# A change to a kernel

A Trainium2 kernel in raw Bass. Each change is traced through the code before it is run; then its result is given, and at the end why.

## The inputs

From the reference program:

~~~python
D_MODEL = 1024
BATCH = 1
SEQ = 512
DEPTH = 2
CHUNK = 64
N_A_LAYERS = DEPTH // 2
N_B_LAYERS = DEPTH - N_A_LAYERS
GMLP_BLOCK = 128
GMLP_WIDTH = D_MODEL
GMLP_GROUPS = 8
GMLP_GROUP_DIM = GMLP_WIDTH // GMLP_GROUPS
ATTN_HEADS = 16
HEAD_DIM = D_MODEL // ATTN_HEADS
LEFT_CHUNKS = 8
BAND_CHUNKS = LEFT_CHUNKS + 1
BAND = BAND_CHUNKS * CHUNK
REL_CLIP = 256
FFN_HIDDEN = 4 * D_MODEL
RMS_EPS = 1e-6
LN_EPS = 1e-5
NEG_INF = -1e30
DEPTH_2 = 1
Q_BLOCK = 128
ROPE_THETA = 10000.0
EPS = 1e-6
GN_EPS = 1e-5
NEG_BIG = -1e30
A_HEADS = 8
A_HEAD_DIM = 64
IDX_HEADS = 8
IDX_DIM = 64
TOPK_MAX = 256
A_WIDTH = A_HEADS * A_HEAD_DIM
R_HEADS = 4
R_QK_DIM = 128
R_V_DIM = 256
R_WIDTH = R_HEADS * R_V_DIM
D_FF = 2816
PLE_DIM = 256
IN_WIDTH = sum(IN_SPLITS)
_drawn_inputs = setup_inputs
def setup_inputs(seed=0):
    out = dict(first_inputs(seed))
    for name, value in second_inputs(seed + 1).items():
        if name != "x":
            out[name + "_2"] = value
    return out
def setup_inputs(seed=0):
    import zlib
    import numpy as np
    out = dict(_drawn_inputs(seed))
    spreads = {}
    factors = {'a_ln_b': 6.324,
     'ffn1_norm_2': 8.0,
     'mix_norm_2': 4.918,
     'ret_gn_2': 8.0,
     'ffn2_norm_2': 8.0,
     'ple_norm_2': 64.0,
     'p_2': 3.166,
     'w_ple_gate_2': 4.689,
     'w_ple_proj_2': 3.167}
    for name, (base, spread) in spreads.items():
        noise = np.random.default_rng([zlib.crc32(name.encode()), seed]).standard_normal(out[name].shape)
        drawn = base * np.exp(spread * noise) if base else spread * noise
        out[name] = __import__('jax').numpy.asarray(drawn.astype(out[name].dtype))
    for name, factor in factors.items():
        out[name] = (out[name] * factor).astype(out[name].dtype)
    return out
~~~

## The kernel

This version passes the check below. Parts that the changes do not touch are left out, as marked.

~~~python
from contextlib import ExitStack, contextmanager
import concourse.bass as bass
from concourse import mybir
F32 = mybir.dt.float32
F32R = mybir.dt.float32r
I32 = mybir.dt.int32
ALU = mybir.AluOpType
ACT = mybir.ActivationFunctionType
AX = mybir.AxisListType.X
P = 128
SEQ = 512
D = 1024
DT = D // P
TT = SEQ // P
SLOTS = 4
UNIT = DT * P
CH = 64
HD = 64
FFN_A = 4096 // P
FFN_B = 2816 // P
NEG = -1e30
TAKEN = -3e38
TWO_PI = 6.283185307179586
TWO_PI_1 = 6.28125
TWO_PI_2 = 507.0 / 2 ** 18
TWO_PI_3 = TWO_PI - TWO_PI_1 - TWO_PI_2
PI_DOWN = 3.1415925
ROUND = 12582912.0
(G_MIX0, G_MIX0_OUT, G_FFN0, G_FFN0_OUT, G_MIX1, G_MIX1_OUT, G_FFN1, G_FFN1_OUT, G_KV,
 G_B_FFN1, G_B_MIX, G_B_FFN2, G_B_PLE, G_B_FINAL, G_RET) = range(15)
C_EPS6, C_EPS5, C_INV64, C_SIGN64, C_INV128, C_SIGN128 = range(6)
# ... lines 32 to 38 stand in the diff
FIRST = {name: sum(n for _, n in PRODUCTS[:k]) for k, (name, _) in enumerate(PRODUCTS)}
UNITS = sum(n for _, n in PRODUCTS)
def weight_plan():
    full = UNIT
    last = groups_of(FFN_B)[-1] * P
# ... lines 44 to 51 left out
class Count:
    def __init__(self, sem, n=0):
        self.sem, self.n, self.terms = sem, n, []
    def now(self, back=0):
        value = self.n - back
        for i, per in self.terms:
            if per:
                value = i * per + value
        return value
    def next(self, k=1):
        self.n += k
        return self.now()
@contextmanager
def loop(eng, times, counts):
    counts = [(c, per) for c, per in counts if per]
    starts = [c.n for c, _ in counts]
    with eng.Fori(0, times) as i:
        for c, per in counts:
            c.terms.append((i, per))
        yield i
    for (c, per), start in zip(counts, starts):
        assert c.n - start == per, (c.sem, c.n - start, per)
        c.terms.pop()
        c.n = start + times * per
def program(nc, xT, weights, gains, cols, lng, lnb, bs, wsT, rel, pos, ident_d, decay, pT, out):
    with ExitStack() as ctx:
        def at(name, kb, shape, dt=F32):
            return nc.alloc_sbuf_tensor_at(name, shape, dt, offset=16512 + int(kb * 1024))
        H = at("H", 0, [P, DT, SEQ])
        M = at("M", 16, [P, DT, SEQ])
        VT = at("VT", 16, [P, TT, D])
# ... lines 83 to 89 stand in the diff
        LNB = at("LNB", 68, [P, D])
        BS = at("BS", 72, [P, DT, P])
        WST = at("WST", 76, [P, DT, P])
        AQIQ = at("AQIQ", 64, [P, 8, SEQ])
        AK = at("AK", 80, [P, SEQ])
        IK = at("IK", 82, [P, SEQ])
        AVW = at("AVW", 84, [P, TT, P])
        SC = at("SC", 86, [P, 1280])
        MK = at("MK", 91, [P, 1280])
        DECAY = at("DECAY", 64, [P, 4, SEQ])
        YN = at("YN", 72, [P, TT, 256])
        RAW = at("RAW", 96, [P, SLOTS, UNIT])
# ... lines 102 to 107 stand in the diff
        PRAW = at("PRAW", 152, [P, 2, SEQ])
        R2 = at("R2", 160, [P, DT, SEQ])
        YAH = at("YAH", 160, [P, 4, SEQ], F32R)
        YAL = at("YAL", 168, [P, 4, SEQ], F32R)
        T = at("T", 176, [P, 4, SEQ])
        SS = at("SS", 184, [P, SEQ])
        RI = at("RI", 186, [P, SEQ])
        PB = at("PB", 188, [P, 3, SEQ])
        PTB = at("PTB", 194, [P, 2, SEQ])
        ROT = at("ROT", 188, [P, 4, SEQ])
        VP = at("VP", 198, [P, 2, TT, P])
        KR = at("KR", 198, [P, SEQ])
        POS = at("POS", 200, [P, SEQ], I32)
        IDENT = at("IDENT", 202, [P, P])
# ... lines 122 to 125 left out
        NM = at("NM", 203.625, [P, 4])
        SUM = at("SUM", 203.6875, [P, 4])
        REC = at("REC", 203.75, [P, 4])
        TOP = at("TOP", 203.8125, [P, 8])
        BN = at("BN", 204, [P, TT, 2, 6])
        MV = at("MV", 204.25, [P, TT, 2])
        SD = at("SD", 204.3125, [P, 4])
        RSD = at("RSD", 204.375, [P, 4])
        QP, KP = T[:, 0:2, :], T[:, 2:4, :]
        COS64, SIN64, COS128, SIN128 = (ROT[:, n, :] for n in range(4))
        PS = ctx.enter_context(nc.psum_tensor("PS", [P, 8, SEQ], F32))
        def sem(name):
            return ctx.enter_context(nc.semaphore(name))
        landed = [sem(f"weights_landed{n}") for n in range(SLOTS)]
        high_split = sem("weights_high_split")
        weights_split = sem("weights_split")
        units_done = sem("units_done")
# ... lines 143 to 149 stand in the diff
        h_ready = sem("hidden_parts_ready")
        residual = sem("residual_ready")
        sq_ready = sem("squares_ready")
        ss_ready = sem("square_sum_ready")
        xh_ready = sem("high_ready")
        stat_ready = sem("stat_ready")
        root_ready = sem("root_ready")
        ri_ready = sem("rinv_ready")
        to_act, act_out = sem("to_act"), sem("act_out")
        dve_self, act_self = sem("dve_self"), sem("act_self")
        v_normed, gate_done, gate_read = sem("v_normed"), sem("gate_done"), sem("gate_read")
        staged, s_done, s_read = sem("heads_staged"), sem("scores_done"), sem("scores_read")
        max_done, exp_done, p_ready = sem("max_done"), sem("exp_done"), sem("probs_ready")
        t_done, pt_ready, pv_done = sem("probs_transposed"), sem("probs_t_ready"), sem("pv_done")
        oh_ready = sem("att_high_ready")
# ... lines 165 to 171 left out
        def col(c):
            return COL[:, c:c + 1]
        def n_of(t):
            return P * (t + 1)
# ... lines 176 to 229 left out
        def _(pe):
# ... lines 231 to 235 left out
            st, sr, pr, pt = Count(staged), Count(s_read), Count(p_ready), Count(pt_ready)
            def product(tiles, xh, xl, ready=None):
                slot = split.n % SLOTS
                pe.wait_ge(weights_split, split.next())
                pe.wait_ge(evacuated, bank.next())
                for k in range(tiles):
# ... lines 242 to 252 stand in the diff
                for k in range(deepest):
                    if k == deepest - 1 and before_last:
                        before_last()
                    for s, (tiles, xh, xl, ready) in enumerate(units):
                        slot = (first + s) % SLOTS
                        kk = k - (deepest - tiles)
                        if k == 0:
                            pe.wait_ge(weights_split, split.next())
                            pe.wait_ge(evacuated, bank.next())
                        if kk < 0:
                            continue
# ... lines 264 to 273 stand in the diff
                if ready is not None:
                    together(*[(DT, xh, xl, ready)] * 3, before_last=before_last)
                    for s in range(5):
                        product(DT, xh, xl)
                else:
                    with loop(pe, 2, [(split, 4), (bank, 4)]):
                        for s in range(4):
                            product(DT, xh, xl)
# ... lines 282 to 309 left out
            def stat(token_major=False):
                pe.wait_ge(ss_ready, ss.next(DT))
                if token_major:
                    for j in range(TT):
                        nc.tensor.matmul(PS[:, 5, j:j + 1], SS[:, j * P:j * P + P], ONES[:, 0:1],
                                         start=True, stop=True)
                nc.tensor.matmul(PS[:, 4, :], ONES[:], SS[:], start=True, stop=True).then_inc(stat_ready, 1)
            def ffn(tiles, gated):
                sizes = groups_of(tiles)
                ups = 2 if gated else 1
                def group(size, first=False):
                    if first:
                        together(*[(DT, XH, XL, xr)] * 3, before_last=stat)
                        product(DT, XH, XL)
                    with loop(pe, size * ups // 4 - first, [(split, 4), (bank, 4)]):
                        for s in range(4):
                            product(DT, XH, XL)
                    hr.next(size)
                    together(*[(size, HH, HL, hr)] * 2)
                    for s in range(6):
                        product(size, HH, HL)
                per = 8 * ups + 8
                group(DT, first=True)
# ... lines 333 to 382 stand in the diff
            products_token_major(xr, lambda: stat(token_major=True))
            products(XH, XL)
            pe.wait_ge(in_gmlp, 64)
            pe.wait_ge(v_normed, 1)
            for g in range(DT):
# ... lines 388 to 392 left out
                last.then_inc(gate_done, 1)
            xr.next(DT)
            products(XH, XL, xr)
            stat()
            xr.next(DT)
            ffn(FFN_A, False)
# ... lines 399 to 410 stand in the diff
            stat()
            xr.next(DT)
            ffn(FFN_B, True)
# ... lines 414 to 422 left out
            for n in range(32):
# ... lines 424 to 426 left out
                r = slice(h % 2 * HD, h % 2 * HD + HD)
                nc.tensor.matmul(PS[:, 4 + n % 4, 0:n_of(t)], AQIQ[r, 4 + h // 2, t * P:t * P + P],
# ... lines 429 to 435 stand in the diff
                for k in range(TT):
                    nc.tensor.matmul(PS[:, 4 + k, 0:SEQ - k * P], KR[:, k * P:k * P + P],
                                     R1[:, bass.ds(2 * h, 1), k * P:SEQ], start=True, stop=True).then_inc(ret_s, 1)
                for t in range(TT):
                    pe.wait_ge(ret_p, sp_.next())
                    for k in range(t + 1):
                        last = nc.tensor.matmul(PS[:, t, 0:256], T[:, k, (t - k) * P:(t - k + 1) * P],
# ... lines 443 to 473 left out
        def _(act):
# ... lines 475 to 483 left out
            def passed():
                act.sem_inc(act_go, 1)
            def square(src):
                if sq.n >= 2:
                    act.wait_ge(ss_ready, sq.now(back=1))
                S.activation(T[:, sq.n % 2, :], src, ACT.Square).then_inc(sq_ready, 1)
                sq.next()
            def pre_norm(gs, free, ready):
                for t in range(DT):
                    act.wait_ge(ready.sem, ready.next())
                    square(H[:, t, :])
                    if t == 0:
# ... lines 496 to 506 stand in the diff
                    S.activation(RT[:, 0:4], PS[:, 5, 0:4], ACT.Sqrt, bias=col(C_EPS6), scale=1.0 / D)\
                     .then_inc(root_ready, 1)
                S.activation(RI[:], PS[:, 4, :], ACT.Sqrt, bias=col(C_EPS6), scale=1.0 / D).then_inc(root_ready, 1)
            def ffn(first, tiles, gated):
                sizes = groups_of(tiles)
                ev.n = SLOTS + first
                def up_plain(n):
                    with loop(act, n // 4, [(ev, 4), (me, 4)]) as i:
                        for s in range(4):
                            act.wait_ge(evacuated, ev.next())
                            S.activation(T[:, 1, :], T[:, 0, :], ACT.Square).then_inc(act_self, 1)
                            act.wait_ge(act_self, me.next())
                            passed()
                            S.activation(HH[:, bass.ds(i * 4 + s, 1), :], T[:, 1:2, :], ACT.Copy)\
                             .then_inc(act_out, 1)
                def up_gated(n):
                    with loop(act, n // 2, [(ev, 4), (ta, 2)]) as i:
                        for s in range(2):
                            act.wait_ge(evacuated, ev.next())
                            S.activation(T[:, 1, :], T[:, 0, :], ACT.Silu).then_inc(act_out, 1)
                            ev.next()
                            act.wait_ge(to_act, ta.next())
                            passed()
                            S.activation(HH[:, bass.ds(i * 2 + s, 1), :], T[:, 2:3, :], ACT.Copy)\
                             .then_inc(act_out, 1)
                up, ups = (up_gated, 2) if gated else (up_plain, 1)
                with loop(act, len(sizes) - 1, [(ev, DT * ups + DT), (ta, DT if gated else 0),
                                                (me, 0 if gated else DT)]):
# ... lines 535 to 568 stand in the diff
                square(H[:, t, :])
                S.activation(XH[:, t, :], H[:, t, :], ACT.Copy, scale=gain(G_MIX0, t)).then_inc(xh_ready, 1)
            stat(token_major=True)
            for j in range(2 * TT):
                act.wait_ge(evacuated, ev.next())
# ... lines 574 to 585 left out
            pre_norm([(G_FFN0, XH)], FIRST["ffn_a0"], hn)
            stat()
            ffn(FIRST["ffn_a0"], FFN_A, False)
            branch_squares(FIRST["att_v"] - DT)
# ... lines 590 to 620 stand in the diff
            def swap_halves(half):
                for b in range(0, P, half):
                    o = b + half if b // half % 2 == 0 else b - half
                    last = S.activation(T[o:o + half, 1, :], T[b:b + half, 0, :], ACT.Copy)
                last.then_inc(act_out, 1)
# ... lines 626 to 640 left out
            with loop(act, 2, [(ev, 4)]):
                for s in range(4):
                    act.wait_ge(evacuated, ev.next())
                    swap_halves(64)
            act.wait_ge(evacuated, FIRST["ret_gate"] + SLOTS)
            def stage_q(i):
# ... lines 647 to 653 stand in the diff
            with loop(act, 4, [(mv, 1), (cp, 2)]) as h:
                S.activation(KR[:], R1[:, bass.ds(2 * h + 1, 1), :], ACT.Copy).then_inc(ret_k, 1)
                act.wait_ge(ret_mv, mv.next())
                S.activation(SD[:], MV[:, :, 1], ACT.Sqrt, bias=col(C_EPS5)).then_inc(ret_sd, 1)
# ... lines 658 to 694 left out
        def _(dve):
# ... lines 696 to 702 left out
            def link(ins):
                ins.then_inc(dve_self, 1)
                dve.wait_ge(dve_self, me.next())
            def passed():
                dve.sem_inc(dve_go, 1)
            def unit():
                slot = done.n % SLOTS
                dve.wait_ge(units_done, done.next())
                return PS[:, slot, :]
# ... lines 712 to 737 left out
            def post_and_pre(g_out, gs):
                for t in range(DT + 1):
                    if t < DT:
                        z = T[:, 2 + t % 2, :]
                        link(V.tensor_tensor(z, M[:, t, :], RI[:], ALU.mult))
                        V.scalar_tensor_tensor(H[:, t, :], z, gain(g_out, t), H[:, t, :],
# ... lines 744 to 750 stand in the diff
                        V.tensor_tensor(M[:, t, :], src, M[:, t, :], ALU.add).then_inc(evacuated, 1)
# ... lines 752 to 757 stand in the diff
                    dve.wait_ge(act_out, ao.next())
                    f = bass.ds(i * n + s, 1)
                    V.tensor_tensor(HL[:, f, :], T[:, src:src + 1, :], HH[:, f, :].bitcast(F32),
                                    ALU.subtract).then_inc(h_ready, 1)
# ... lines 762 to 782 left out
                with loop(dve, len(sizes) - 1, [(done, DT * ups + DT), (ao, DT * ups)]):
                    up(DT)
                    with loop(dve, 2, [(done, 4)]) as i:
                        for s in range(4):
                            slot = done.n % SLOTS
                            unit()
                            f = bass.ds(i * 4 + s, 1)
                            V.tensor_tensor(M[:, f, :], PS[:, slot:slot + 1, :], M[:, f, :], ALU.add)\
# ... lines 791 to 796 stand in the diff
                        src = unit()
                        z = T[:, 2 + t % 2, :]
                        V.tensor_tensor(z, src, M[:, t, :], ALU.add).then_inc(evacuated, 1)
                        dve.wait_ge(evacuated, done.now())
                        V.scalar_tensor_tensor(H[:, t, :], z, 0.5, H[:, t, :], ALU.mult, ALU.add)\
# ... lines 802 to 836 stand in the diff
                pre_tile(t, x_parts(G_MIX0))
            rinv(token_major=True)
            dve.wait_ge(ri_ready, ri.now())
            for half in range(2):
                first = done.n
                dve.wait_ge(units_done, done.next(4))
# ... lines 843 to 889 left out
            def token_major(half, to):
                first = done.n
                dve.wait_ge(units_done, done.next(4))
                for j in range(TT):
                    V.tensor_scalar(VT[:, j, half * SEQ:half * SEQ + SEQ], PS[:, (first + j) % SLOTS, :],
# ... lines 895 to 947 stand in the diff
                V.tensor_tensor(T[:, 0, :], unit(), RI[:], ALU.mult).then_inc(evacuated, 1)
                dve.wait_ge(evacuated, done.now())
                V.scalar_tensor_tensor(T[:, 2, :], T[:, 0, :], scale, cos, ALU.mult, ALU.mult)
                if between:
                    between()
                dve.wait_ge(act_out, ao.next())
# ... lines 954 to 997 left out
            for t in range(TT):
                c = slice(off(t), off(t) + n_of(t))
                ok = SC[:, c]
                link(V.tensor_scalar(ok, ok, 0.5 * NEG, None, ALU.is_gt))
                if t:
# ... lines 1003 to 1012 stand in the diff
                for k in range(TT):
                    n = SEQ - k * P
                    dve.wait_ge(ret_s, rs.next())
                    V.tensor_tensor(T[:, k:k + 1, 0:n], PS[:, 4 + k:5 + k, 0:n], DECAY[:, bass.ds(h, 1), 0:n],
# ... lines 1017 to 1078 left out
def lay_out(i):
# ... lines 1080 to 1084 left out
    def unit(w):
        parts.append(tiles(w).reshape(P, -1))
    def columns(w, f):
        unit(w[:, f * P:f * P + P])
    def feature_major(w):
        for f in range(w.shape[1] // P):
            columns(w, f)
# ... lines 1092 to 1102 left out
    def ffn_b(gate, up, low):
        first = 0
        for size in groups_of(FFN_B):
# ... lines 1106 to 1109 left out
            first += size * P
    w_in = i["a_w_in"][0]
    token_major(w_in[:, D:])
    feature_major(w_in[:, :D])
# ... lines 1114 to 1121 stand in the diff
    sizes = (512, 64, 64, 512, 64, 8, 512, 512, D, D, D, D)
    w, at = [], 0
    for n in sizes:
# ... lines 1125 to 1154 left out
    for half, inv, sign in ((32, C_INV64, C_SIGN64), (64, C_INV128, C_SIGN128)):
# ... lines 1156 to 1159 left out
    rel = i["b_rel_bias"][0][:, np.clip(distance, -256, 256) + 256].transpose(1, 0, 2)
# ... lines 1161 to 1189 left out
~~~

## The check

Each version is built for the chip and then run in the instruction-level simulator with its race detector on. The run must end, and the outputs must be finite and agree with the reference within bounds. A version can fail by a data race, a semaphore race, a deadlock, NaN or inf, wrong values, a read of memory that it has not written, or a refusal by the build. The simulator fills memory that was never written with NaN and refuses most reads of bytes that still belong to an earlier tile.

## Change 1, to the kernel above

~~~diff
--- before.py
+++ after.py
@@ -32,7 +32,7 @@
 def groups_of(tiles):
     return [min(DT, tiles - g) for g in range(0, tiles, DT)]
 PRODUCTS = (("gmlp_v", 8), ("gmlp_u", 8), ("gmlp_out", 8), ("ffn_a0", 2 * FFN_A),
-            ("att_v", 8), ("att_k", 8), ("att_q", 8), ("att_out", 8), ("ffn_a1", 2 * FFN_A),
+            ("att_v", 8), ("att_kq", 16), ("att_out", 8), ("ffn_a1", 2 * FFN_A),
             ("ffn_b1", 2 * FFN_B + 8 * len(groups_of(FFN_B))), ("mix_heads", 11), ("ret_qk", 8), ("ret_v", 8),
             ("ret_gate", 8), ("merge", 32), ("mix_out", 8), ("ffn_b2", 2 * FFN_B + 8 * len(groups_of(FFN_B))),
             ("ple", 16))
@@ -83,7 +83,7 @@
         MGL = at("MGL", 16, [P, DT, SEQ], F32R)
         XH = at("XH", 32, [P, DT, SEQ], F32R)
         XL = at("XL", 48, [P, DT, SEQ], F32R)
-        BIAS = at("BIAS", 32, [P, 16, SEQ])
+        ANG = at("ANG", 32, [P, 3, SEQ])
         HH = at("HH", 64, [P, DT, SEQ], F32R)
         HL = at("HL", 80, [P, DT, SEQ], F32R)
         LNG = at("LNG", 64, [P, D])
@@ -102,6 +102,8 @@
         WH = at("WH", 112, [P, SLOTS, UNIT], F32R)
         WL = at("WL", 128, [P, SLOTS, UNIT], F32R)
         R1 = at("R1", 144, [P, DT, SEQ])
+        BIAS = at("BIAS", 144, [P, 4, SEQ])
+        KQ = at("KQ", 152, [P, 4, SEQ])
         MGH = at("MGH", 144, [P, DT, SEQ], F32R)
         PTH = at("PTH", 144, [P, 2, SEQ], F32R)
         PTL = at("PTL", 148, [P, 2, SEQ], F32R)
@@ -143,7 +145,8 @@
         evacuated = sem("evacuated")
         pool_go, act_go, dve_go = sem("pool_go"), sem("act_go"), sem("dve_go")
         in_x, in_const, in_gmlp = sem("in_x"), sem("in_const"), sem("in_gmlp")
-        in_bias, in_pos, in_decay, in_p = sem("in_bias"), sem("in_pos"), sem("in_decay"), sem("in_p")
+        in_pos, in_decay, in_p = sem("in_pos"), sem("in_decay"), sem("in_p")
+        in_bias = [sem(f"in_bias{a}") for a in range(2)]
         out_written = sem("out_written")
         ones_set = sem("ones_set")
         x_ready = sem("x_parts_ready")
@@ -242,11 +245,12 @@
                     if ready is not None:
                         pe.wait_ge(ready.sem, ready.now(back=tiles - 1 - k))
                     w = slice(k * P, k * P + P)
-                    nc.tensor.matmul(PS[:, slot, :], WH[:, slot, w], xh[:, k, :], start=(k == 0), stop=False)
-                    nc.tensor.matmul(PS[:, slot, :], WH[:, slot, w], xl[:, k, :], start=False, stop=False)
-                    last = nc.tensor.matmul(PS[:, slot, :], WL[:, slot, w], xh[:, k, :],
-                                            start=False, stop=(k == tiles - 1))
+                    last = three_passes(slot, slot, w, xh, xl, k, k == tiles - 1)
                 last.then_inc(units_done, 1)
+            def three_passes(bank_, slot, w, xh, xl, k, stop):
+                nc.tensor.matmul(PS[:, bank_, :], WH[:, slot, w], xh[:, k, :], start=(k == 0), stop=False)
+                nc.tensor.matmul(PS[:, bank_, :], WH[:, slot, w], xl[:, k, :], start=False, stop=False)
+                return nc.tensor.matmul(PS[:, bank_, :], WL[:, slot, w], xh[:, k, :], start=False, stop=stop)
             def together(*units, before_last=None):
                 first = split.n
                 deepest = max(tiles for tiles, *_ in units)
@@ -264,10 +268,7 @@
                         if all(ready is not before for *_, before in units[:s]):
                             pe.wait_ge(ready.sem, ready.now(back=tiles - 1 - kk))
                         w = slice(kk * P, kk * P + P)
-                        nc.tensor.matmul(PS[:, slot, :], WH[:, slot, w], xh[:, kk, :], start=(kk == 0), stop=False)
-                        nc.tensor.matmul(PS[:, slot, :], WH[:, slot, w], xl[:, kk, :], start=False, stop=False)
-                        last = nc.tensor.matmul(PS[:, slot, :], WL[:, slot, w], xh[:, kk, :],
-                                                start=False, stop=(kk == tiles - 1))
+                        last = three_passes(slot, slot, w, xh, xl, kk, kk == tiles - 1)
                         if kk == tiles - 1:
                             last.then_inc(units_done, 1)
             def products(xh, xl, ready=None, before_last=None):
@@ -333,50 +334,64 @@
                 with loop(pe, len(sizes) - 2, [(split, per), (bank, per), (hr, DT)]):
                     group(DT)
                 group(sizes[-1])
-            def attention(rounds, k_of, v_of):
-                pe.wait_ge(evacuated, bank.now() + SLOTS)
-                with loop(pe, rounds, [(st, 2), (sr, 16), (pr, 16), (pt, 16), (hr, 2)]):
-                    sr0, pr0, pt0 = sr.n, pr.n, pt.n
-                    def scores(n):
-                        a, hh, t = n // 8, n // 4 % 2, n % 4
-                        if n % 8 == 0:
-                            pe.wait_ge(staged, st.next())
-                        if n >= 2:
-                            sr.n = sr0 + n - 1
-                            pe.wait_ge(s_read, sr.now())
-                        r = slice(hh * HD, hh * HD + HD)
-                        nc.tensor.matmul(PS[:, 4 + n % 2, 0:n_of(t)], QP[r, a, t * P:t * P + P],
-                                         k_of(a)[r, 0:n_of(t)], start=True, stop=True).then_inc(s_done, 1)
-                    def transposes(n):
-                        pr.n = pr0 + n + 1
-                        pe.wait_ge(p_ready, pr.now())
-                        if n >= 2:
-                            pt.n = pt0 + n - 1
-                            pe.wait_ge(pt_ready, pt.now())
-                        for k in range(n % 4 + 1):
-                            last = nc.tensor.transpose(PS[:, 6 + n % 2, k * P:k * P + P],
-                                                       PB[:, n % 3, k * P:k * P + P], IDENT[:])
-                        last.then_inc(t_done, 1)
-                    def values(n):
-                        a, hh, t = n // 8, n // 4 % 2, n % 4
-                        pt.n = pt0 + n + 1
+            def attention_round(k_of, v_of, outs, ahead):
+                sr0, pr0, pt0 = sr.n, pr.n, pt.n
+                def piece(u, k0, k1):
+                    xh, xl = ((XH, XL), (HH, HL))[u // 2]
+                    if k0 == 0:
+                        pe.wait_ge(weights_split, split.next())
+                        pe.wait_ge(evacuated, bank.next() + 2)
+                    slot = (split.n - 1) % SLOTS
+                    for k in range(k0, k1):
+                        w = slice(k * P, k * P + P)
+                        last = three_passes(2 + u % 2, slot, w, xh, xl, k, k == DT - 1)
+                    if k1 == DT:
+                        last.then_inc(units_done, 1)
+                def scores(n):
+                    a, hh, t = n // 8, n // 4 % 2, n % 4
+                    if n % 8 == 0:
+                        pe.wait_ge(staged, st.next())
+                    if n >= 2:
+                        sr.n = sr0 + n - 1
+                        pe.wait_ge(s_read, sr.now())
+                    r = slice(hh * HD, hh * HD + HD)
+                    nc.tensor.matmul(PS[:, 4 + n % 2, 0:n_of(t)], QP[r, a, t * P:t * P + P],
+                                     k_of(a)[r, 0:n_of(t)], start=True, stop=True).then_inc(s_done, 1)
+                def transposes(n):
+                    pr.n = pr0 + n + 1
+                    pe.wait_ge(p_ready, pr.now())
+                    if n >= 2:
+                        pt.n = pt0 + n - 1
                         pe.wait_ge(pt_ready, pt.now())
-                        if n == 0:
-                            pe.wait_ge(h_ready, hr.now())
-                        for k in range(t + 1):
-                            last = nc.tensor.matmul(PS[hh * HD:hh * HD + HD, a, t * P:t * P + P],
-                                                    v_of(a, hh, k), PTB[:, n % 2, k * P:k * P + P],
-                                                    start=(k == 0), stop=(k == t))
-                        last.then_inc(pv_done, 1)
-                    for n in range(19):
-                        if n < 16:
-                            scores(n)
-                        if 2 <= n < 18:
-                            transposes(n - 2)
-                        if n >= 3:
-                            values(n - 3)
-                    sr.n = sr0 + 16
-                    hr.next(2)
+                    for k in range(n % 4 + 1):
+                        last = nc.tensor.transpose(PS[:, 6 + n % 2, k * P:k * P + P],
+                                                   PB[:, n % 3, k * P:k * P + P], IDENT[:])
+                    last.then_inc(t_done, 1)
+                def values(n):
+                    a, hh, t = n // 8, n // 4 % 2, n % 4
+                    pt.n = pt0 + n + 1
+                    pe.wait_ge(pt_ready, pt.now())
+                    if n == 0 and outs is not None:
+                        pe.wait_ge(outs.sem, outs.now())
+                    for k in range(t + 1):
+                        last = nc.tensor.matmul(PS[hh * HD:hh * HD + HD, a, t * P:t * P + P],
+                                                v_of(a, hh, k), PTB[:, n % 2, k * P:k * P + P],
+                                                start=(k == 0), stop=(k == t))
+                    last.then_inc(pv_done, 1)
+                if ahead:
+                    piece(0, 0, DT)
+                for n in range(19):
+                    if n < 16:
+                        scores(n)
+                    if 2 <= n < 18:
+                        transposes(n - 2)
+                    if n >= 3:
+                        values(n - 3)
+                    if ahead and n < 12:
+                        piece(1 + n // 4, n % 4 * 2, n % 4 * 2 + 2)
+                sr.n = sr0 + 16
+                if outs is not None:
+                    outs.next(2)
             pe.wait_ge(in_const, 48)
             pe.wait_ge(ones_set, 1)
             xr.next(DT)
@@ -399,12 +414,20 @@
             stat()
             xr.next(DT)
             products_token_major(xr, lambda: stat(token_major=True))
-            products(XH, XL)
+            pe.wait_ge(h_ready, hr.next(DT))
+            for xh, xl in ((XH, XL), (XH, XL), (HH, HL), (HH, HL)):
+                product(DT, xh, xl)
+            pe.wait_ge(evacuated, bank.now() + SLOTS)
+            outs = Count(oh_ready)
+            def first_round(ahead):
+                attention_round(lambda a: KP[:, a, :], lambda a, hh, k: VP[:, a, k, hh * HD:hh * HD + HD],
+                                outs, ahead)
+            with loop(pe, 3, [(st, 2), (sr, 16), (pr, 16), (pt, 16), (outs, 2), (split, 4), (bank, 4)]) as i:
+                first_round(True)
+            first_round(False)
+            pe.wait_ge(oh_ready, outs.now())
             hr.next(DT)
             products(HH, HL, hr)
-            attention(4, lambda a: KP[:, a, :], lambda a, hh, k: VP[:, a, k, hh * HD:hh * HD + HD])
-            pe.wait_ge(h_ready, hr.now())
-            products(HH, HL)
             stat()
             xr.next(DT)
             ffn(FFN_A, False)
@@ -429,7 +452,9 @@
                                  IK[r, 0:n_of(t)], start=True, stop=True).then_inc(index_done, 1)
             products(XH, XL)
             products_token_major()
-            attention(2, lambda a: AK[:, :], lambda a, hh, k: AVW[:, k, 0:HD])
+            pe.wait_ge(evacuated, bank.now() + SLOTS)
+            with loop(pe, 2, [(st, 2), (sr, 16), (pr, 16), (pt, 16), (hr, 2)]):
+                attention_round(lambda a: AK[:, :], lambda a, hh, k: AVW[:, k, 0:HD], hr, False)
             kr, sp_, ny, cp = Count(ret_k), Count(ret_p), Count(ret_n), Count(ret_c)
             with loop(pe, 4, [(kr, 1), (sp_, 4), (ny, 4)]) as h:
                 pe.wait_ge(ret_k, kr.next())
@@ -496,11 +521,14 @@
                         act.wait_ge(units_done, free + SLOTS)
                     for g, dst in gs:
                         S.activation(dst[:, t, :], H[:, t, :], ACT.Copy, scale=gain(g, t)).then_inc(xh_ready, 1)
-            def branch_squares(first):
+            def branch_squares(first, tables=False):
                 ev.n = SLOTS + first
                 for t in range(DT):
                     act.wait_ge(evacuated, ev.next())
                     square(M[:, t, :])
+                    if tables and t < 4:
+                        act.wait_ge(to_act, ta.next())
+                        S.activation(ROT[:, (1, 0, 3, 2)[t], :], ANG[:, 1, :], ACT.Sin).then_inc(act_out, 1)
             def stat(token_major=False):
                 act.wait_ge(stat_ready, sr.next())
                 if token_major:
@@ -535,34 +563,34 @@
                     up(DT)
                     ev.next(DT)
                 up(sizes[-1])
-            def attention(rounds, stage, oh):
-                with loop(act, rounds, [(mx, 16), (td, 16), (pv, 16)]) as i:
-                    stage(i)
-                    mx0, td0, pv0 = mx.n, td.n, pv.n
-                    for n in range(18):
-                        if n < 16:
-                            t = n % 4
-                            mx.n = mx0 + n + 1
-                            act.wait_ge(max_done, mx.now())
-                            p = PB[:, n % 3, 0:n_of(t)]
-                            S.activation(p, p, ACT.Exp, bias=NM[:, t:t + 1],
-                                         accum_out=SUM[:, t:t + 1]).then_inc(exp_done, 1)
-                        if n >= 2:
-                            c = n - 2
-                            td.n = td0 + c + 1
-                            act.wait_ge(t_done, td.now())
-                            if c >= 2:
-                                pv.n = pv0 + c - 1
-                                act.wait_ge(pv_done, pv.now())
-                            S.activation(PTB[:, c % 2, 0:n_of(c % 4)], PS[:, 6 + c % 2, 0:n_of(c % 4)],
-                                         ACT.Copy).then_inc(pt_ready, 1)
-                        if n in (11, 17):
-                            a = (n - 11) // 6
-                            pv.n = pv0 + 8 * a + 8
+            def attention_round(i, stage, output, more=None):
+                stage(i)
+                mx0, td0, pv0 = mx.n, td.n, pv.n
+                for n in range(18):
+                    if n < 16:
+                        t = n % 4
+                        mx.n = mx0 + n + 1
+                        act.wait_ge(max_done, mx.now())
+                        p = PB[:, n % 3, 0:n_of(t)]
+                        S.activation(p, p, ACT.Exp, bias=NM[:, t:t + 1],
+                                     accum_out=SUM[:, t:t + 1]).then_inc(exp_done, 1)
+                        if more and n % 8 == 7:
+                            more(n // 8)
+                    if n >= 2:
+                        c = n - 2
+                        td.n = td0 + c + 1
+                        act.wait_ge(t_done, td.now())
+                        if c >= 2:
+                            pv.n = pv0 + c - 1
                             act.wait_ge(pv_done, pv.now())
-                            passed()
-                            S.activation(oh[:, bass.ds(i * 2 + a, 1), :], PS[:, a:a + 1, :], ACT.Copy)\
-                             .then_inc(oh_ready, 1)
+                        S.activation(PTB[:, c % 2, 0:n_of(c % 4)], PS[:, 6 + c % 2, 0:n_of(c % 4)],
+                                     ACT.Copy).then_inc(pt_ready, 1)
+                    if n in (11, 17):
+                        a = (n - 11) // 6
+                        pv.n = pv0 + 8 * a + 8
+                        act.wait_ge(pv_done, pv.now())
+                        passed()
+                        output(i, a)
             act.wait_ge(in_x, 16)
             act.wait_ge(in_const, 48)
             for t in range(DT):
@@ -590,31 +618,42 @@
             stat()
             pre_norm([(G_KV, XH), (G_MIX1, HH)], FIRST["att_v"], hn)
             stat(token_major=True)
-            act.wait_ge(units_done, FIRST["att_q"] + SLOTS)
-            for h in range(0, 16, 2):
-                act.dma_start(BIAS[:, h:h + 2, :], rel[:, h:h + 2, :]).then_inc(in_bias, 16)
-            act.wait_ge(evacuated, FIRST["att_out"] + SLOTS)
+            def load_bias(i, a):
+                h = bass.ds(i * 4 + 2 * a, 2)
+                to = slice(2 * a, 2 * a + 2)
+                act.dma_start(BIAS[CH:P, to, :], rel[CH:P, h, :]).then_inc(in_bias[a], 16)
+                act.dma_start(BIAS[0:CH, to, 0:SEQ - CH], rel[0:CH, h, 0:SEQ - CH]).then_inc(in_bias[a], 16)
+            def pair_of(i, a):
+                return VT[:, :, bass.ds(i * 256 + a * P, P)]
             def stage_pairs(i):
+                act.wait_ge(evacuated, ev.next(4))
                 for a in range(2):
-                    f = bass.ds(i * 2 + a, 1)
-                    S.activation(QP[:, a:a + 1, :], R1[:, f, :], ACT.Copy)
-                    S.activation(KP[:, a:a + 1, :], R2[:, f, :], ACT.Copy)
-                    S.activation(VP[:, a, :, :], VT[:, :, bass.ds(i * 256 + a * P, P)], ACT.Copy)\
-                     .then_inc(staged, 1)
-            attention(4, stage_pairs, HH)
+                    S.activation(KP[:, a:a + 1, :], KQ[:, a:a + 1, :], ACT.Copy)
+                    S.activation(QP[:, a:a + 1, :], KQ[:, 2 + a:3 + a, :], ACT.Copy)
+                    S.activation(VP[:, a, :, :], pair_of(i, a), ACT.Copy).then_inc(staged, 1)
+            def output(i, a):
+                S.activation(pair_of(i, a), PS[:, a, :].rearrange("p (t n) -> p t n", t=TT), ACT.Copy)\
+                 .then_inc(oh_ready, 1)
+            load_bias(0, 0)
+            load_bias(0, 1)
+            ev.n = SLOTS + FIRST["att_kq"]
+            with loop(act, 3, [(mx, 16), (td, 16), (pv, 16), (ev, 4)]) as i:
+                attention_round(i, stage_pairs, output, lambda a: load_bias(i + 1, a))
+            attention_round(3, stage_pairs, output)
+            act.wait_ge(units_done, FIRST["att_out"] + SLOTS)
+            for f in range(DT):
+                S.activation(HH[:, f, :].rearrange("p (t n) -> p t n", t=TT), VT[:, :, f * P:f * P + P], ACT.Copy)\
+                 .then_inc(xh_ready, 1)
             branch_squares(FIRST["att_out"])
             stat()
             pre_norm([(G_FFN1, XH)], FIRST["ffn_a1"], hn)
             stat()
             ffn(FIRST["ffn_a1"], FFN_A, False)
-            branch_squares(FIRST["ffn_b1"] - DT)
-            stat()
             act.dma_start(POS[:], pos).then_inc(in_pos, 16)
+            branch_squares(FIRST["ffn_b1"] - DT, tables=True)
+            stat()
             pre_norm([(G_B_FFN1, XH)], FIRST["ffn_b1"], hn)
             stat()
-            for n in (1, 0, 3, 2):
-                act.wait_ge(to_act, ta.next())
-                S.activation(ROT[:, n, :], T[:, 1, :], ACT.Sin).then_inc(act_out, 1)
             ffn(FIRST["ffn_b1"], FFN_B, True)
             pre_norm([(G_B_MIX, XH)], FIRST["mix_heads"] - DT, hn)
             stat(token_major=True)
@@ -647,7 +686,10 @@
                 for a in range(2):
                     S.activation(QP[:, a:a + 1, :], AQIQ[:, bass.ds(i * 2 + a, 1), :], ACT.Copy)\
                      .then_inc(staged, 1)
-            attention(2, stage_q, YAH)
+            def output_parts(i, a):
+                S.activation(YAH[:, bass.ds(i * 2 + a, 1), :], PS[:, a:a + 1, :], ACT.Copy).then_inc(oh_ready, 1)
+            with loop(act, 2, [(mx, 16), (td, 16), (pv, 16)]) as i:
+                attention_round(i, stage_q, output_parts)
             act.wait_ge(h_ready, 2 * FFN_A + 2 * DT + FFN_B + 4)
             act.dma_start(DECAY[:], decay).then_inc(in_decay, 16)
             mv, cp = Count(ret_mv), Count(ret_c)
@@ -744,7 +786,7 @@
                                                ALU.mult, ALU.add).then_inc(residual, 1)
                     if t:
                         pre_tile(t - 1, gs)
-            def branch(added):
+            def branch(added, tables=False):
                 for t in range(DT):
                     src = unit()
                     if added:
@@ -752,6 +794,8 @@
                     else:
                         V.tensor_copy(M[:, t, :], src).then_inc(evacuated, 1)
                     add_square(t == 0)
+                    if tables and t < 5:
+                        rotation_tables(t)
             def ffn(tiles, gated, tail):
                 sizes = groups_of(tiles)
                 def low(i, n, s, src):
@@ -791,6 +835,29 @@
                              .then_inc(evacuated, 1)
                 up(sizes[-1])
                 tail()
+            def rotation_tables(step):
+                a, k = ANG[:, 1, :], ANG[:, 2, :]
+                n = step // 2
+                if step:
+                    dve.wait_ge(act_out, ao.next())
+                if step in (2, 4):
+                    sine = ROT[:, step - 1, :]
+                    V.tensor_scalar(sine, sine, col((C_SIGN64, C_SIGN128)[n - 1]), None, ALU.mult)
+                if step == 0:
+                    dve.wait_ge(in_pos, 16)
+                    link(V.tensor_copy(ANG[:, 0, :], POS[:]))
+                if step in (0, 2):
+                    link(V.tensor_scalar(a, ANG[:, 0, :], col((C_INV64, C_INV128)[n]), None, ALU.mult))
+                    link(V.tensor_scalar(k, a, 1.0 / TWO_PI, ROUND, ALU.mult, ALU.add))
+                    link(V.tensor_scalar(k, k, -ROUND, None, ALU.add))
+                    for part in (TWO_PI_1, TWO_PI_2, TWO_PI_3):
+                        link(V.scalar_tensor_tensor(a, k, -part, a, ALU.mult, ALU.add))
+                if step in (1, 3):
+                    link(V.tensor_scalar(a, a, TWO_PI / 4, None, ALU.add))
+                    link(V.tensor_scalar(k, a, PI_DOWN, -TWO_PI, ALU.is_gt, ALU.mult))
+                    link(V.tensor_tensor(a, a, k, ALU.add))
+                if step < 4:
+                    V.tensor_scalar(a, a, PI_DOWN, -PI_DOWN, ALU.min, ALU.max).then_inc(to_act, 1)
             def half_step(gs):
                 for t in range(DT + 1):
                     if t < DT:
@@ -802,35 +869,29 @@
                          .then_inc(residual, 1)
                     if t:
                         pre_tile(t - 1, gs)
-            def attention(rounds, add, dh, dl):
-                with loop(dve, rounds, [(sd, 16), (ex, 16), (td, 16), (oh, 2), (me, 16)]) as i:
-                    sd0, td0 = sd.n, td.n
-                    for n in range(18):
-                        if n < 16:
-                            t = n % 4
-                            sd.n = sd0 + n + 1
-                            dve.wait_ge(s_done, sd.now())
-                            if n >= 3:
-                                td.n = td0 + n - 2
-                                dve.wait_ge(t_done, td.now())
-                            add(i, n, PB[:, n % 3, 0:n_of(t)], PS[:, 4 + n % 2, 0:n_of(t)]).then_inc(s_read, 1)
-                            dve.wait_ge(s_read, sd.now())
-                            V.tensor_reduce(NM[:, t:t + 1], PB[:, n % 3, 0:n_of(t)], axis=AX, op=ALU.max,
-                                            negate=True).then_inc(max_done, 1)
-                        if 1 <= n < 17:
-                            m = n - 1
-                            t = m % 4
-                            dve.wait_ge(exp_done, ex.next())
-                            link(V.reciprocal(REC[:, t:t + 1], SUM[:, t:t + 1]))
-                            V.tensor_scalar(PB[:, m % 3, 0:n_of(t)], PB[:, m % 3, 0:n_of(t)], REC[:, t:t + 1],
-                                            None, ALU.mult).then_inc(p_ready, 1)
-                        if n in (12, 17):
-                            a = (n - 12) // 5
-                            f = bass.ds(i * 2 + a, 1)
-                            dve.wait_ge(oh_ready, oh.next())
-                            V.tensor_tensor(dl[:, f, :], PS[:, a:a + 1, :], dh[:, f, :].bitcast(F32),
-                                            ALU.subtract).then_inc(h_ready, 1)
-                    sd.n, td.n = sd0 + 16, td0 + 16
+            def attention_round(i, add, between):
+                sd0, td0 = sd.n, td.n
+                for n in range(18):
+                    if n < 16:
+                        t = n % 4
+                        sd.n = sd0 + n + 1
+                        dve.wait_ge(s_done, sd.now())
+                        if n >= 3:
+                            td.n = td0 + n - 2
+                            dve.wait_ge(t_done, td.now())
+                        add(n, PB[:, n % 3, 0:n_of(t)], PS[:, 4 + n % 2, 0:n_of(t)]).then_inc(s_read, 1)
+                        dve.wait_ge(s_read, sd.now())
+                        V.tensor_reduce(NM[:, t:t + 1], PB[:, n % 3, 0:n_of(t)], axis=AX, op=ALU.max,
+                                        negate=True).then_inc(max_done, 1)
+                    if 1 <= n < 17:
+                        m = n - 1
+                        t = m % 4
+                        dve.wait_ge(exp_done, ex.next())
+                        link(V.reciprocal(REC[:, t:t + 1], SUM[:, t:t + 1]))
+                        V.tensor_scalar(PB[:, m % 3, 0:n_of(t)], PB[:, m % 3, 0:n_of(t)], REC[:, t:t + 1],
+                                        None, ALU.mult).then_inc(p_ready, 1)
+                    between(i, n)
+                sd.n, td.n = sd0 + 16, td0 + 16
             dve.wait_ge(in_x, 16)
             dve.wait_ge(in_const, 48)
             for t in range(DT):
@@ -895,53 +956,43 @@
                                     RT[:, 4 + j:5 + j], None, ALU.mult).then_inc(evacuated, 1)
             token_major(0, VT)
             token_major(1, VT)
-            with loop(dve, 2, [(done, 4)]) as i:
-                for s in range(4):
-                    slot = done.n % SLOTS
-                    unit()
-                    V.tensor_tensor(R2[:, bass.ds(i * 4 + s, 1), :], PS[:, slot:slot + 1, :],
-                                    RI[:].rearrange("p (a n) -> p a n", a=1), ALU.mult).then_inc(evacuated, 1)
-            with loop(dve, 2, [(done, 4)]) as i:
-                for s in range(4):
-                    slot = done.n % SLOTS
-                    unit()
-                    V.scalar_tensor_tensor(R1[:, bass.ds(i * 4 + s, 1), :], PS[:, slot:slot + 1, :], HD ** -0.5,
-                                           RI[:].rearrange("p (a n) -> p a n", a=1), ALU.mult, ALU.mult)\
+            bias_in, st = [Count(x) for x in in_bias], Count(staged)
+            link(V.memset(BIAS[0:CH, :, SEQ - CH:SEQ], NEG))
+            def take_kq(n, src):
+                if n < 2:
+                    V.tensor_tensor(KQ[:, n, :], src, RI[:], ALU.mult).then_inc(evacuated, 1)
+                else:
+                    V.scalar_tensor_tensor(KQ[:, n, :], src, HD ** -0.5, RI[:], ALU.mult, ALU.mult)\
                      .then_inc(evacuated, 1)
-            dve.wait_ge(in_bias, 16 * 8)
-            link(V.memset(BIAS[0:CH, :, SEQ - CH:SEQ], NEG))
-            def add_bias(i, n, dst, src):
-                a, hh, t = n // 8, n // 4 % 2, n % 4
-                b = BIAS[:, bass.ds(i * 4 + 2 * a + hh, 1), SEQ - n_of(t):SEQ]
-                return V.tensor_tensor(dst.rearrange("p (a n) -> p a n", a=1),
-                                       src.rearrange("p (a n) -> p a n", a=1), b, ALU.add)
-            attention(4, add_bias, HH, HL)
+            def add_bias(n, dst, src):
+                if n % 8 == 0:
+                    dve.wait_ge(in_bias[n // 8], bias_in[n // 8].next(32))
+                return V.tensor_tensor(dst, src, BIAS[:, n // 4, SEQ - n_of(n % 4):SEQ], ALU.add)
+            def next_kq(i, n):
+                if n in (1, 5, 9, 13):
+                    if n == 1:
+                        dve.wait_ge(staged, st.next(2))
+                    dve.wait_ge(units_done, done.next())
+                    take_kq(n // 4, PS[:, 2 + n // 4 % 2, :])
+            for n in range(4):
+                take_kq(n, unit())
+            with loop(dve, 3, [(sd, 16), (ex, 16), (td, 16), (me, 16), (st, 2), (done, 4)]
+                      + [(x, 32) for x in bias_in]) as i:
+                attention_round(i, add_bias, next_kq)
+            attention_round(3, add_bias, lambda i, n: None)
+            for f in range(DT):
+                dve.wait_ge(xh_ready, xh.next())
+                V.tensor_tensor(HL[:, f, :].rearrange("p (t n) -> p t n", t=TT), VT[:, :, f * P:f * P + P],
+                                HH[:, f, :].rearrange("p (t n) -> p t n", t=TT).bitcast(F32), ALU.subtract)\
+                 .then_inc(h_ready, 1)
             branch(False)
             rinv()
             post_and_pre(G_MIX1_OUT, x_parts(G_FFN1))
             rinv()
-            ffn(FFN_A, False, lambda: branch(True))
+            ffn(FFN_A, False, lambda: branch(True, tables=True))
             rinv()
             post_and_pre(G_FFN1_OUT, x_parts(G_B_FFN1))
             rinv()
-            dve.wait_ge(in_pos, 16)
-            link(V.tensor_copy(T[:, 0, :], POS[:]))
-            for n, (inv, sign) in enumerate(((C_INV64, C_SIGN64), (C_INV128, C_SIGN128))):
-                a, k = T[:, 1, :], T[:, 2, :]
-                link(V.tensor_scalar(a, T[:, 0, :], col(inv), None, ALU.mult))
-                link(V.tensor_scalar(k, a, 1.0 / TWO_PI, ROUND, ALU.mult, ALU.add))
-                link(V.tensor_scalar(k, k, -ROUND, None, ALU.add))
-                for part in (TWO_PI_1, TWO_PI_2, TWO_PI_3):
-                    link(V.scalar_tensor_tensor(a, k, -part, a, ALU.mult, ALU.add))
-                V.tensor_scalar(a, a, PI_DOWN, -PI_DOWN, ALU.min, ALU.max).then_inc(to_act, 1)
-                dve.wait_ge(act_out, ao.next())
-                link(V.tensor_scalar(a, a, TWO_PI / 4, None, ALU.add))
-                link(V.tensor_scalar(k, a, PI_DOWN, -TWO_PI, ALU.is_gt, ALU.mult))
-                link(V.tensor_tensor(a, a, k, ALU.add))
-                V.tensor_scalar(a, a, PI_DOWN, -PI_DOWN, ALU.min, ALU.max).then_inc(to_act, 1)
-                sine = ROT[:, 2 * n + 1, :]
-                V.tensor_scalar(sine, sine, col(sign), None, ALU.mult)
-                dve.wait_ge(act_out, ao.next())
             ffn(FFN_B, True, lambda: half_step(x_parts(G_B_MIX)))
             rinv(token_major=True)
             def rotate(dst, cos, sin, scale, between=None):
@@ -1003,10 +1054,19 @@
                     link(V.tensor_scalar(MK[:, c], MK[:, c], 0.5 * TAKEN, None, ALU.is_lt))
                     link(V.tensor_tensor(ok, ok, MK[:, c], ALU.mult))
                 link(V.tensor_scalar(MK[:, c], ok, -NEG, NEG, ALU.mult, ALU.add))
-            def add_mask(i, n, dst, src):
+            def add_mask(n, dst, src):
                 t = n % 4
                 return V.tensor_tensor(dst, src, MK[:, off(t):off(t) + n_of(t)], ALU.add)
-            attention(2, add_mask, YAH, YAL)
+            def low_outputs(i, n):
+                if n in (12, 17):
+                    a = (n - 12) // 5
+                    f = bass.ds(i * 2 + a, 1)
+                    dve.wait_ge(oh_ready, oh.next())
+                    V.tensor_tensor(YAL[:, f, :], PS[:, a:a + 1, :], YAH[:, f, :].bitcast(F32),
+                                    ALU.subtract).then_inc(h_ready, 1)
+            oh.n = DT
+            with loop(dve, 2, [(sd, 16), (ex, 16), (td, 16), (oh, 2), (me, 16)]) as i:
+                attention_round(i, add_mask, low_outputs)
             dve.wait_ge(in_decay, 16)
             rs, ry, rd, rt = Count(ret_s), Count(ret_y), Count(ret_sd), Count(ret_t)
             with loop(dve, 4, [(rs, 4), (ry, 4), (rd, 1), (rt, 2), (me, 5)]) as h:
@@ -1114,8 +1174,10 @@
     feature_major(i["a_w_out"][0])
     ffn_a(i["w_up"][0], i["w_down"][0])
     token_major(i["w_v"])
-    feature_major(i["w_k"])
-    feature_major(i["b_w_q"][0])
+    for f in range(0, DT, 2):
+        for w in (i["w_k"], i["b_w_q"][0]):
+            columns(w, f)
+            columns(w, f + 1)
     feature_major(i["b_w_o"][0])
     ffn_a(i["w_up"][1], i["w_down"][1])
     ffn_b(i["ffn1_w_gate_2"][0], i["ffn1_w_up_2"][0], i["ffn1_w_down_2"][0])
~~~

### Trace

1. The diff, hunk by hunk.
 - `PRODUCTS`: `att_k` and `att_q` become `att_kq`, 16 units.
 - Buffers: `ANG` is at 32 to 38 KiB over `XH`; `BIAS` is at 144 to 152 and `KQ` at 152 to 160, both over `R1`.
 - Semaphores: `in_bias` becomes two.
 - PE: `three_passes` is factored out. `attention_round` adds `piece` in banks 2 and 3. The call site runs 4 products, three rounds with `ahead`, one without, then the out products.
 - PE, B layer: `attention_round` is called in a loop of 2.
 - ACT: `branch_squares` gains Sin steps. Attention is per round with `more` and `output`, outputs go to `VT`, and HH copies follow at the end.
 - DVE: `rotation_tables`, `next_kq`, new `add_bias`, HL after the rounds, and `low_outputs` with `oh.n = DT`.
 - Host: k and q columns are interleaved in pairs.

2. Unit order. gmlp takes 24 units and ffn_a0 takes 64, so `att_v` starts at 88, `att_kq` at 96 and `att_out` at 112. The host emits k f, k f+1, q f, q f+1. PE takes XH, XH, HH, HH, and `take_kq` puts n<2 into KQ 0,1 unscaled and n≥2 into 2,3 with `HD ** -0.5`. `stage_pairs` copies 0:2 to KP and 2:4 to QP, so the order agrees.

3. Can a piece overwrite an unread bank? `pe.wait_ge(evacuated, bank.next() + 2)`; `evacuated` carries a base of SLOTS, so unit g being out means g+5.
 - Unit 100 (u=0) waits 103, already met by the earlier wait for 104.
 - u=2 is unit 102: 103+2=105, so unit 100 has left bank 2. u=3 waits 106, so unit 101 has left bank 3.
 - Next round u=0 is unit 104: 107, so unit 102 is out.
 - After the rounds, unit 114 in bank 2 waits 115, which covers unit 110. Unit 112 in bank 0 follows `pe.wait_ge(oh_ready, outs.now())` at 8.
 DVE reads `2 + n // 4 % 2` at n=1,5,9,13: banks 2,3,2,3. The banks are safe.

4. Does the round deadlock? PE at n=4 needs unit 100 evacuated; DVE does that at its n=1, needing scores 0 and 1, exp 0 and `staged` 2, all issued before. PE at n=8 needs unit 101, taken at DVE n=5, which needs scores 5 and transposes(2), issued at PE n=4. The final piece ends at n=11, before DVE n=13. `stage_pairs(1)` waits 108, units through 103. No cycle shows. The weight splitter's lines are left out.

5. KQ and staging. DVE waits `staged` for 2 per round before overwriting KQ. ACT restages QP, KP and VP only after `max_done` 16 and `pv_done` 16 of the previous round, so PE has read them.

6. Bias. `load_bias` posts two DMAs of 16; DVE waits 32 on `in_bias[n // 8]`. Refill of half a is issued after ACT has waited `max_done` for n=7 or 15; the reduce follows `dve.wait_ge(s_read, ...)`, so the adds that read that half are done. The last refill, i=2, covers heads 12 to 15. The memset covers rows 0:64, columns 448:512, which no DMA writes. The DMA waits for its full count, as the Trainium skill's DMA page asks.

7. Counts. `h_ready`: 8 for the G_MIX1 low parts, waited by `hr.next(DT)`, then 8 from the HL loop; the total in ACT's later wait is unchanged. `oh_ready` is 8 after A, matching `oh.n = DT`. `xh_ready` gains 8 on ACT and 8 `xh.next()` on DVE.

8. Rotation tables. At t=0 DVE writes ANG; XH's last readers are the final ups, before the downs that `unit()` waits for. Sin 0 to 3 write ROT 1,0,3,2, and steps 1 to 4 wait one each; step 2 scales ROT 1 and step 4 ROT 3. Step 1 changes `a` after Sin 0 is reported. ROT lies over PB, whose attention is over. Pre-norm rewrites XH after ACT's fourth Sin. This closes.

9. HH and HL overwrite. `act.wait_ge(units_done, FIRST["att_out"] + SLOTS)` is 116: unit 111, the last q piece, is done, so HH and HL are no longer read. DVE writes HL after `xh_ready`. `branch(False)` writes M over VT after unit 112, which needs all 8 HL increments.

10. Who orders ACT's own VT write before ACT's read? `output(3, 1)` at n=17 writes `VT[:, :, 896:1024]` with `.then_inc(oh_ready, 1)`. The only wait before the HH copies is `units_done` 116. Units 108 to 111 finished in round 2 (i=2), so that wait says nothing about this write. PE waits `oh_ready`, but ACT does not, and nothing returns to ACT from PE there.

11. The copy f=7 reads `VT[:, :, 896:1024]` on ACT. Between lie seven copies of 512 elements, none with an ACT wait. For f=6, `output(3, 0)` at n=11 is followed by waits on `pv_done` for later values; PE's round-3 values do not wait on `oh_ready` of that round, so those prove no completion either. Outputs of rounds 0 to 2 are covered through PE's `outs` wait in the following round, which feeds `pv_done`.

12. Does queue order suffice? The Trainium skill's VectorE page says a same-engine read-after-write without a semaphore is unsafe when adjacent, reports the same for a ScalarE accumulator output used as the next operand, and says one intervening DVE op removed it in its measurement. The kernel itself puts `act.wait_ge(act_self, me.next())` between a ScalarE write and its ScalarE read. On timing the seven copies would probably cover the write; as an ordering, nothing links the two, which is what a race detector looks at.

13. Weighing. Banks, counts, bias refill and tables close. The open place is the VT write at the end of round 3 read by the same engine with no wait, present on every schedule. Forecast: the detector reports a data race on VT; a pass remains possible if it accepts queue distance on one engine.

Verdict before the run: it fails with a data race (chance of passing: 42 in 100).

### Result

The version failed with a data race.

~~~text
RaceCondition: Single-core race (core 0)
READ(VT_51) without proper synchronization with prior op WRITE(VT_51) which is Activation instruction #352, but this READ is only synchronized with Activation instructions through #351.
Prior Instruction I-9209 : ACT Activation out=[dt.float32@VT_51_set+896:[[4096, 128], [1024, 4], [1, 128]]] in=[dt.float32@PS_set+512:[[4096, 128], [1, 512]], 0, 1, 0] func=ActivationFunctionType.Copy  update:S[att_high_ready]++1
Current Instruction I-9218 : ACT Activation out=[dt.float32r@HH_56_set+3584:[[4096, 128], [1, 512]]] in=[dt.float32@VT_51_set+896:[[4096, 128], [1024, 4], [1, 128]], 0, 1, 0] func=ActivationFunctionType.Copy  update:S[high_ready]++1
~~~

## Trying a fix

Steps 10 and 11 already found this. Instruction #352 (I-9209) is `output(3, 1)`, writing `VT_51` from offset 896 with an `att_high_ready` increment; I-9218 is the copy for f=7, covered only through #351. ACT must itself wait until `oh_ready` reaches 8, which covers f=6 too.

~~~diff
--- before.py
+++ after.py
@@ -641,4 +641,5 @@
                 attention_round(i, stage_pairs, output, lambda a: load_bias(i + 1, a))
             attention_round(3, stage_pairs, output)
+            act.wait_ge(oh_ready, DT)
             act.wait_ge(units_done, FIRST["att_out"] + SLOTS)
             for f in range(DT):
~~~

Four rounds of two outputs give `oh_ready` exactly 8, so the wait covers every VT write before the HH copies read it. All eight increments are attached to ACT instructions issued before the wait, so it adds no cycle, and the B layer's increments come after it. No count changes. The remaining risk is a second fault hidden behind the first, in the HH and HL copies, the rotation tables or left-out lines; the printed orderings there appear to close. Chance of passing: 82 in 100.

The patched version passed the check.

The run confirms that waiting on ACT for `oh_ready` at 8 removes the reported race and that the check finds no second fault; the patched version was not run on a chip. The patch cures the fault. It stands earlier than the fault needs: a wait just before the copy f=7 would order the same read.

## Why change 1 failed

The rule comes from the message: an ACT read needs a wait or an explicit drain that proves an earlier ACT write complete; issue order alone does not count. Before the change no such read existed: ACT copied `PS[:, a:a + 1, :]` straight into HH, and DVE read HH only after its own wait on `oh_ready`.

Harm on a chip is unclear (not run). The VectorE page reports stale same-engine reads between consecutive ops, and that one intervening DVE op removed them. Seven ACT copies stand between here, which makes staleness unlikely; the measurement with an intervening op was made on DVE.

The trace in hindsight. The forecast was right, and steps 10 and 11 decided it for f=7.

Step 11 is false on f=6: "those prove no completion either". `output(3, 0)` at n=11 precedes the `PTB` copies of n=12 to 17. Their `pt_ready` feeds the `pv_done` of 16 that ACT awaits at n=17, so that earlier output is proven complete before the copies begin.

The pass of the patched version, which differs by one wait, settles for the check the doubts closed in steps 3 to 9, the weight splitter that step 4 could not see included. The guess in step 12 about timing stays open.

To carry over. When a change makes one engine both write and later read a buffer, here ACT's `VT` outputs and `HH` copies, find a wait on that engine that proves the last write complete. A wait that work issued before that write can meet does not count.
